# A change to a kernel

A Trainium2 kernel in Tile for eight cores. Each change is traced through the code before it is run; then its result is given, and at the end why.

## The inputs

From the reference program:

~~~python
D_MODEL = 2048
BATCH = 1
SEQ = 512
DEPTH = 1
D_CONV = D_MODEL // 2
CONV_WIDTH = 31
D_POOL = D_MODEL // 2
POOL_WINDOWS = (2, 4, 8, 16)
N_POOL_GROUPS = len(POOL_WINDOWS)
POOL_GROUP_DIM = D_POOL // N_POOL_GROUPS
N_BRANCHES = 2
D_IN_PROJ = 2 * D_CONV + D_POOL + N_BRANCHES * D_MODEL
D_FF = 5632
FFN_CONV_WIDTH = 3
PLE_DIM = 256
EPS = 1e-6
kernel_name = "hybrid_conformer_pool_gated_block"
_drawn_inputs = setup_float32
def setup_float32(seed: int = 0) -> dict:
    key = jax.random.key(0)
    ks = jax.random.split(key, 32)
    nrm = lambda k, shape, scale: jax.random.normal(k, shape, jnp.float32) * scale
    gain = lambda k, n: 1.0 + 0.01 * jax.random.normal(k, (n,), jnp.float32)
    return {
        "x": nrm(ks[0], (BATCH, SEQ, D_MODEL), 1.0),
        "p": nrm(ks[1], (DEPTH, BATCH, SEQ, PLE_DIM), 1.0),
        "mix_pre_g": gain(ks[2], D_MODEL),
        "w_in": nrm(ks[3], (D_MODEL, D_IN_PROJ), D_MODEL ** -0.5),
        "conv_a_w": nrm(ks[4], (CONV_WIDTH, D_CONV), CONV_WIDTH ** -0.5),
        "conv_a_b": nrm(ks[5], (D_CONV,), 0.01),
        "ln_a_g": gain(ks[6], D_CONV),
        "ln_a_b": nrm(ks[7], (D_CONV,), 0.01),
        "w_a_out": nrm(ks[8], (D_CONV, D_MODEL), D_CONV ** -0.5),
        "pool_w": nrm(ks[9], (N_POOL_GROUPS, POOL_GROUP_DIM, POOL_GROUP_DIM), POOL_GROUP_DIM ** -0.5),
        "pool_scale": 1.0 + 0.1 * jax.random.normal(ks[10], (D_POOL,), jnp.float32),
        "w_b_out": nrm(ks[11], (D_POOL, D_MODEL), D_POOL ** -0.5),
        "w_o": nrm(ks[12], (D_MODEL, D_MODEL), D_MODEL ** -0.5),
        "mix_post_g": gain(ks[13], D_MODEL),
        "ffn_pre_g": gain(ks[14], D_MODEL),
        "w_up": nrm(ks[15], (D_MODEL, 2 * D_FF), D_MODEL ** -0.5),
        "conv_f_w": nrm(ks[16], (FFN_CONV_WIDTH, 2 * D_FF), FFN_CONV_WIDTH ** -0.5),
        "conv_f_b": nrm(ks[17], (2 * D_FF,), 0.01),
        "w_down": nrm(ks[18], (D_FF, D_MODEL), D_FF ** -0.5),
        "ffn_post_g": gain(ks[19], D_MODEL),
        "w_ple": nrm(ks[20], (PLE_DIM, D_MODEL), PLE_DIM ** -0.5),
        "w_ple_gate": nrm(ks[21], (D_MODEL, D_MODEL), D_MODEL ** -0.5),
        "ple_post_g": gain(ks[22], D_MODEL),
    }
def setup_float32(seed=0):
    import zlib
    import numpy as np
    out = dict(_drawn_inputs(seed))
    spreads = {}
    factors = {'mix_pre_g': 6.708,
     'conv_a_b': 23.226,
     'ln_a_g': 46.657,
     'ln_a_b': 49.544,
     'mix_post_g': 30.668,
     'ffn_pre_g': 36.441,
     'conv_f_b': 37.076,
     'ffn_post_g': 173.955,
     'ple_post_g': 200.0}
    for name, (base, spread) in spreads.items():
        noise = np.random.default_rng([zlib.crc32(name.encode()), seed]).standard_normal(out[name].shape)
        drawn = base * np.exp(spread * noise) if base else spread * noise
        out[name] = __import__('jax').numpy.asarray(drawn.astype(out[name].dtype))
    for name, factor in factors.items():
        out[name] = (out[name] * factor).astype(out[name].dtype)
    return out
def setup_inputs():
    return {k: jnp.asarray(v).astype(jnp.bfloat16) for k, v in setup_float32(0).items()}
~~~

## The kernel

This version passes the check below.

~~~python
from concourse import bass, mybir
from concourse.libnrt import logical_to_physical_core_id
from concourse.masks import make_identity
from concourse.replica_groups import get_dma_mask_from_physical
G8 = [list(range(8))]
BF = mybir.dt.bfloat16
F32 = mybir.dt.float32
F16 = mybir.dt.float16
I32 = mybir.dt.int32
ALU = mybir.AluOpType
AF = mybir.ActivationFunctionType
AX = mybir.AxisListType
EPS = 1e-6
KB = 1024
ALL = ("core_a", "core_b", "hbm")
def input_shard_spec():
    return {
        "conv_a_w": (None, ALL),
        "conv_a_b": (ALL,),
        "ln_a_g": (ALL,),
        "ln_a_b": (ALL,),
        "w_a_out": (None, ALL),
        "w_b_out": (None, ALL),
        "w_o": (ALL, None),
        "w_down": (ALL, None),
    }
def kernel(tc, ins, outs):
    nc = tc.nc
    out = outs[0][0]
    x = ins["x"][0]
    pin = ins["p"][0, 0]
    ds = bass.ds
    pid = nc.sync.partition_id()
    pid_v = nc.vector.partition_id()
    from contextlib import ExitStack
    es = ExitStack()
    cst = es.enter_context(tc.sbuf_pool(name="cst", bufs=1))
    ar = es.enter_context(tc.sbuf_pool(name="arena", bufs=1))
    agp = es.enter_context(tc.sbuf_pool(name="agp", bufs=1))
    wk = es.enter_context(tc.sbuf_pool(name="wk", bufs=2))
    psm = es.enter_context(tc.psum_pool(name="psm", bufs=7))
    pss = es.enter_context(tc.psum_pool(name="pss", bufs=1))
    def at(name, shape, off, dt=BF, **kw):
        return ar.tile(shape, dt, name=name, offset=int(off * KB), **kw)
    xt = at("xt", [128, 4, 2048], 0)
    hT = at("hT", [128, 16, 512], 50, F16)
    win_ag = at("win_ag", [128, 16, 128], 16)
    win_av = at("win_av", [128, 16, 128], 20)
    win_b = at("win_b", [128, 16, 128], 24)
    win_ga = at("win_ga", [128, 16, 256], 66)
    win_gb = at("win_gb", [128, 16, 256], 74)
    dg = at("dg", [128, 31, 32], 82)
    pg = at("pg", [128, 16, 32], 84)
    cv = at("cv", [128, 4, 512], 85, F16)
    pv = at("pv", [128, 4, 512], 105, F16)
    poolw = at("poolw", [128, 8, 256], 90)
    wb = at("wb", [128, 8, 256], 94)
    pwT = at("pwT", [128, 8, 256], 98)
    wa = at("wa", [128, 8, 256], 126)
    Wp = at("Wp", [128, 8, 256], 130)
    wo = at("wo", [128, 2, 2048], 134)
    sgt = at("sgt", [128, 2, 4, 256], 142, F16)
    E = mybir.EngineType
    es.enter_context(tc.manual_schedule(engines={E.PE, E.DVE, E.Activation, E.SP, E.Pool}))
    w_in = ins["w_in"]
    def win_load(t, base, wd):
        nc.sync.dma_start(out=t[:], in_=w_in[:, ds(pid * wd + base, wd)].rearrange("(j p) c -> p j c", p=128))
    prmA = cst.tile([16, 128], BF, name="prmA")
    prmB = cst.tile([57, 128], BF, name="prmB")
    prmC = cst.tile([44, 128], BF, name="prmC")
    def x_load(m):
        nc.sync.dma_start(out=xt[:, m, :], in_=x[m * 128:(m + 1) * 128, :])
    nc.scalar.dma_start(out=prmA[:], in_=ins["mix_pre_g"].rearrange("(r c) -> r c", c=128))
    for m in range(4):
        x_load(m)
    xo, pot, gb_ = [], [], []
    cfw = ins["conv_f_w"]
    cfb = ins["conv_f_b"]
    def gain(nm):
        t = cst.tile([128, 512], BF, name=nm)
        gb_.append(t)
        for q in range(4):
            d = nc.sync.dma_start(out=t[q * 32:(q + 1) * 32, :], in_=ins[nm][q * 512:(q + 1) * 512].partition_broadcast(32))
            if "h20" in sends:
                after(d, sends["h20"])
            yield
    def small_loads():
        for s in range(2):
            for k in range(3):
                nc.sync.dma_start(
                    out=prmC[s * 15 + k * 5:s * 15 + k * 5 + 5, :],
                    in_=cfw[k, ds(pid * 704 + s * 5632, 640)].rearrange("(r c) -> r c", c=128))
                yield
            nc.sync.dma_start(
                out=prmC[40:43, s * 64:(s + 1) * 64], in_=cfw[:, ds(pid * 704 + (s * 5632 + 640), 64)])
            yield
            nc.sync.dma_start(
                out=prmC[30 + s * 5:35 + s * 5, :],
                in_=cfb[ds(pid * 704 + s * 5632, 640)].rearrange("(r c) -> r c", c=128))
            yield
            nc.sync.dma_start(
                out=prmC[43:44, s * 64:(s + 1) * 64],
                in_=cfb[ds(pid * 704 + (s * 5632 + 640), 64)].unsqueeze(0))
            yield
        for h in range(2):
            t = cst.tile([128, 512], BF, name=f"xo{h}")
            xo.append(t)
            for q in range(4):
                nc.sync.dma_start(out=t[q * 32:(q + 1) * 32, :], in_=x[ds(pid * 32 + h * 256, 32), q * 512:(q + 1) * 512])
                yield
        yield from gain("mix_post_g")
    sends = {}
    small = small_loads()
    def some(n=3):
        for _ in range(n):
            next(small, None)
    def win_halves(t, base, order):
        for i in order:
            nc.sync.dma_start(
                out=t[:, 8 * i:8 * i + 8, :],
                in_=w_in[i * 1024:(i + 1) * 1024, ds(pid * 128 + base, 128)].rearrange("(j p) c -> p j c", p=128))
    win_halves(win_ag, 1024, (1, 0))
    win_halves(win_av, 0, (0, 1))
    some()
    win_halves(win_b, 2048, (0, 1))
    some()
    onesf = cst.tile([128, 128], F32, name="onesf")
    nc.gpsimd.memset(onesf[:], 1.0)
    warm = cst.tile([1, 1], F32, name="warm")
    nc.scalar.activation(warm[:], onesf[0:1, 0:1], AF.Sigmoid)
    nc.scalar.dma_start(out=prmB[0:16, :], in_=ins["ffn_pre_g"].rearrange("(r c) -> r c", c=128))
    nc.scalar.dma_start(out=prmB[16:47, :], in_=ins["conv_a_w"][:, :])
    nc.scalar.dma_start(out=prmB[47:48, :], in_=ins["ln_a_g"][:].unsqueeze(0))
    nc.scalar.dma_start(out=prmB[48:49, :], in_=ins["ln_a_b"][:].unsqueeze(0))
    nc.scalar.dma_start(out=prmB[49:57, :], in_=ins["pool_scale"].rearrange("(r c) -> r c", c=128))
    cab = cst.tile([1, 128], BF, name="cab")
    nc.scalar.dma_start(out=cab[:], in_=ins["conv_a_b"][:].unsqueeze(0))
    win_load(win_ga, 3072, 256)
    some()
    win_load(win_gb, 5120, 256)
    some()
    nc.sync.dma_start(out=poolw[:], in_=ins["pool_w"].rearrange("g (h p) d -> p (g h) d", p=128))
    some()
    nc.sync.dma_start(out=wb[:], in_=ins["w_b_out"].rearrange("(j p) c -> p j c", p=128))
    some()
    nc.sync.dma_start(out=wa[:], in_=ins["w_a_out"].rearrange("(j p) c -> p j c", p=128))
    some(99)
    def wo_load(k):
        return nc.sync.dma_start(out=wo[:, k, :], in_=ins["w_o"][k * 128:(k + 1) * 128, :])
    w_up = ins["w_up"]
    wup = [ar.tile([128, 4, 1408], BF, name=f"wup{kq}", offset=o * KB) for kq, o in enumerate((0, 16, 28, 39))]
    def wup_load(kq, s):
        return nc.sync.dma_start(
            out=wup[kq][:, :, s * 704:(s + 1) * 704],
            in_=w_up[kq * 512:(kq + 1) * 512, ds(pid * 704 + s * 5632, 704)].rearrange("(j p) c -> p j c", p=128))
    for i in range(2):
        wup_load(2, i)
    identf = cst.tile([128, 128], F32, name="identf")
    make_identity(nc, identf[:])
    ident = cst.tile([128, 128], BF, name="ident")
    nc.vector.tensor_copy(ident[:], identf[:])
    ident16 = cst.tile([128, 128], F16, name="ident16")
    nc.vector.tensor_copy(ident16[:], identf[:])
    sel = cst.tile([128, 2, 32], BF, name="sel")
    nc.gpsimd.memset(sel[:], 0.0)
    base16 = cst.tile([128, 16], F32, name="base16")
    nc.vector.reduce_sum(base16[:], identf[:].rearrange("p (r a) -> p a r", a=16), axis=AX.X)
    for m in range(2):
        nc.vector.tensor_copy(sel[:, m, m * 16:(m + 1) * 16], base16[:])
    base32 = cst.tile([128, 32], F32, name="base32")
    nc.vector.reduce_sum(base32[:], identf[:].rearrange("p (q t) -> p t q", t=32), axis=AX.X)
    comb = cst.tile([128, 4, 32], F32, name="comb")
    nc.vector.tensor_scalar(comb[:], base32[:].unsqueeze(1).to_broadcast([128, 4, 32]), 1.0 / 2048, None, ALU.mult)
    onesb = cst.tile([1, 128], BF, name="onesb")
    nc.gpsimd.memset(onesb[:], 1.0)
    b32h = cst.tile([128, 32], F16, name="b32h")
    nc.vector.tensor_copy(b32h[:], base32[:])
    ctab = cst.tile([128, 8, 16], F32, name="ctab")
    etab = cst.tile([128, 8, 16], F32, name="etab")
    nc.gpsimd.memset(ctab[:], 0.0)
    nc.gpsimd.memset(etab[:], 1.0)
    for g in range(4):
        w = 2 ** (g + 1)
        nc.gpsimd.memset(ctab[:, 2 * g:2 * g + 2, 0:w], 1.0 / w)
        nc.gpsimd.memset(ctab[:, 2 * g:2 * g + 2, 0:1], 1.0 / w - 1.0)
        for t in range(w - 1):
            nc.gpsimd.memset(etab[:, 2 * g:2 * g + 2, t:t + 1], float(w) / (t + 1))
    cj = cst.tile([128, 16], F32, name="cj")
    ej = cst.tile([128, 16], F32, name="ej")
    nc.vector.tensor_copy(cj[:], ctab[:].rearrange("p a b -> p (a b)")[:, ds(pid_v * 16, 16)])
    nc.vector.tensor_copy(ej[:], etab[:].rearrange("p a b -> p (a b)")[:, ds(pid_v * 16, 16)])
    mhalf = cst.tile([128, 4], F32, name="mhalf")
    nc.gpsimd.memset(mhalf[:], -0.5)
    def rsqrt_of(src, n, tag):
        ms = wk.tile([128, n], F32, name="ms" + tag)
        nc.vector.tensor_scalar(ms[:], src, EPS, None, ALU.add)
        r = wk.tile([128, n], F32, name="rs" + tag)
        nc.gpsimd.tensor_tensor(r[:], ms[:], mhalf[:, 0:n], ALU.pow)
        return r[:]
    def drain(gen):
        for _ in gen:
            pass
    def after(d, prev):
        tc.add_manual_dep(d.ins, prev.ins.name, mybir.DependencyInfo(mybir.DependencyClass.Sync, mybir.DependencyReason.DATA), reason="dma turn")
    class Exchange:
        def __init__(self, name, **dsts):
            self.dsts, self.keys = dsts, list(dsts)
            self.cm = tc.collective(replica_groups=G8, shared_outs=list(dsts.values()), sems=len(dsts), stream=name)
            self.cc = self.cm.__enter__()
        def send(self, key, src, **pattern):
            recv, dst = self.cc.sems[self.keys.index(key)], self.dsts[key]
            inc = self.cc.remote_dma_broadcast_einops(dst, src, remote_sem=recv, **pattern)
            sends[key] = self.cc.last_trigger
            self.cc.wait_inc(recv, inc, acquire=[dst])
        def gather(self, key, src):
            self.send(key, src, repeat="R p f -> S p R f")
        def alltoall(self, key, src):
            self.send(key, src, rearrange="R (S a) f -> S (R a) f")
        def close(self):
            self.cm.__exit__(None, None, None)
    sta = cst.tile([128, 8, 8], F32, name="sta")
    pall = agp.tile([128, 8, 512], F16, name="pall", offset=0)
    sal = agp.tile([128, 8, 512], F16, name="sal", offset=8 * KB)
    sall = [sal[:, 4 * h:4 * h + 4, :].rearrange("p r (s f) -> p (r s) f", s=2) for h in range(2)]
    mixer = Exchange("mixer", stats=sta[:], pld=pall[:], silu0=sall[0], silu1=sall[1])
    pA = psm.tile([128, 16], BF, name="mm")
    nc.tensor.transpose(pA[:], prmA[:], ident[0:16, 0:16])
    gT = cst.tile([128, 16], F32, name="gT")
    nc.vector.tensor_copy(gT[:], pA[:])
    junk = at("junk", [128, 2048], 102)
    junkv = at("junkv", [128, 2048], 106)
    ssx = cst.tile([128, 4], F32, name="ssx")
    sqs = []
    for m in range(4):
        hs = slice(m * 128, (m + 1) * 128)
        na = 7 if m == 3 else 6
        for j0, n, on_act in ((16 - na, na, True), (0, 8, False), (8, 8 - na, False)):
            tp = psm.tile([128, n, 128], BF, name="mm")
            for i in range(n):
                nc.tensor.transpose(tp[:, i, :], xt[:, m, (j0 + i) * 128:(j0 + i + 1) * 128], ident[:])
            if on_act:
                for i in range(n):
                    nc.scalar.activation(hT[:, j0 + i, hs], tp[:, i, :], AF.Copy, scale=gT[:, j0 + i:j0 + i + 1])
            else:
                nc.vector.tensor_tensor(
                    hT[:, j0:j0 + n, hs], tp[:], gT[:, j0:j0 + n].unsqueeze(2).to_broadcast([128, n, 128]), ALU.mult)
    for m in range(1):
        sq = at(f"sq{m}", [128, 2048], 134 + 8 * m, F32)
        nc.gpsimd.tensor_tensor(sq[:], xt[:, m, :], xt[:, m, :], ALU.mult)
        for w in (1024, 512, 256):
            nc.gpsimd.tensor_tensor(sq[:, 0:w], sq[:, 0:w], sq[:, w:2 * w], ALU.add)
        sqs.append(sq)
    for m in (2, 3, 1, 0):
        if m < 1:
            nc.vector.reduce_sum(ssx[:, m:m + 1], sqs[m][:, 0:256], axis=AX.X)
        elif m < 3:
            nc.scalar.activation(junk[:], xt[:, m, :], AF.Square, accum_out=ssx[:, m:m + 1])
        else:
            nc.vector.scalar_tensor_tensor(junkv[:], xt[:, m, :], 1.0, xt[:, m, :], ALU.mult, ALU.mult, accum_out=ssx[:, m:m + 1])
    msx = cst.tile([128, 4], F32, name="msx")
    nc.vector.tensor_scalar(msx[:], ssx[:], 1.0 / 2048, None, ALU.mult)
    rx = rsqrt_of(msx[:], 4, "x")
    rdiag = at("rdiag", [128, 4, 128], 118, F32)
    for m in range(4):
        nc.vector.tensor_scalar(rdiag[:, m, :], identf[:], rx[:, m:m + 1], None, ALU.mult)
    def proj(wt, c0, ks=range(16)):
        ps = psm.tile([128, 512], F32, name="mm")
        for i, k in enumerate(ks):
            nc.tensor.matmul(ps[:], wt[:, k, c0:c0 + 128], hT[:, k, :], start=(i == 0), stop=(i == 15))
        return ps
    pB = psm.tile([128, 57], BF, name="mm")
    nc.tensor.transpose(pB[:], prmB[:], ident[0:57, 0:57])
    prm = cst.tile([128, 57], F32, name="prm")
    nc.vector.tensor_copy(prm[:], pB[:])
    g2T = prm[:, 0:16]
    ps_g = proj(win_ag, 0, [*range(9, 16), *range(9)])
    ps_v = proj(win_av, 0)
    nc.vector.tensor_tensor(dg[:], base32[:].unsqueeze(1).to_broadcast([128, 31, 32]), prm[:, 16:47].unsqueeze(2).to_broadcast([128, 31, 32]), ALU.mult)
    nc.vector.tensor_tensor(pg[:], base32[:].unsqueeze(1).to_broadcast([128, 16, 32]), cj[:].unsqueeze(2).to_broadcast([128, 16, 32]), ALU.mult)
    prb = pss.tile([128, 512], F32, name="st")
    for m in range(4):
        nc.tensor.matmul(prb[:, m * 128:(m + 1) * 128], onesf[:], rdiag[:, m, :], start=True, stop=True)
    rb = at("rb", [128, 512], 123, F32)
    nc.vector.tensor_copy(rb[:], prb[:])
    tg = wk.tile([128, 512], F32, name="f2k", bufs=3)
    nc.vector.tensor_tensor(tg[:], ps_g[:], rb[:], ALU.mult)
    sg = at("sg", [128, 512], 112, F16)
    nc.scalar.activation(sg[:], tg[:], AF.Sigmoid)
    tv = at("tv", [128, 512], 113, F16)
    nc.vector.tensor_tensor(tv[:], ps_v[:], rb[:], ALU.mult)
    abuf = at("abuf", [128, 544], 116, F16)
    nc.gpsimd.memset(abuf[:, 0:30], 0.0)
    nc.vector.tensor_tensor(abuf[:, 30:542], tv[:], sg[:], ALU.mult)
    ps_b = proj(win_b, 0)
    ub = at("ub", [128, 528], 102, F16)
    nc.gpsimd.memset(ub[:, 0:16], 0.0)
    nc.vector.tensor_tensor(ub[:, 16:528], ps_b[:], rb[:], ALU.mult)
    tpf = {}
    def fold_t(g):
        for dh in range(2):
            tpf[g, dh] = tp = psm.tile([128, 2, 128], BF, name="mm")
            for ch in range(2):
                nc.tensor.transpose(tp[:, ch, :], poolw[:, g * 2 + ch, dh * 128:(dh + 1) * 128], ident[:])
    def fold_e(g):
        for dh in range(2):
            i = g * 2 + dh
            nc.scalar.activation(pwT[:, i, :], tpf[g, dh][:].rearrange("p a b -> p (a b)"), AF.Copy, scale=prm[:, 49 + i:50 + i])
    def taps(wt, src, n, off):
        acc = [psm.tile([128, 512], F32, name="mm") for _ in range(4)]
        for t in range((n + 3) // 4):
            for i in range(4):
                for j in range(4):
                    k = 4 * t + j
                    if k < n:
                        o = off(k)
                        nc.tensor.matmul(
                            acc[i][32 * j:32 * j + 32, :], wt[32 * i:32 * i + 32, k, :], src[32 * i:32 * i + 32, o:o + 512],
                            start=(t == 0), stop=(k + 4 >= n), tile_position=(32 * i, 32 * j))
        return acc
    def evac4(dst, acc):
        for i in range(4):
            if i % 2:
                nc.scalar.copy(dst[:, i, :], acc[i][:])
            else:
                nc.vector.tensor_copy(dst[:, i, :], acc[i][:])
    psg = {}
    def gate_mm(h, i, nt, ks=range(16)):
        hs = slice(h * 256, (h + 1) * 256)
        if ks[0] == 0:
            psg[h, i, nt] = psm.tile([128, 256], F32, name="mm")
        for k in ks:
            nc.tensor.matmul(psg[h, i, nt][:], (win_ga, win_gb)[i][:, k, nt * 128:(nt + 1) * 128], hT[:, k, hs], start=(k == 0), stop=(k == 15))
    def gate_ev(h, i, nt):
        tg = wk.tile([128, 256], F32, name="c3", bufs=4)
        nc.vector.tensor_tensor(tg[:], psg[h, i, nt][:], rb[:, h * 256:(h + 1) * 256], ALU.mult)
        nc.scalar.activation(sgt[:, h, 2 * i + nt, :], tg[:], AF.Sigmoid)
    evac4(cv, taps(dg, abuf, 31, lambda k: k))
    gate_mm(0, 0, 0)
    pc2 = [psm.tile([128, 2, 128], F32, name="mm") for _ in range(2)]
    pc = [pc2[m // 2][:, m % 2, :] for m in range(4)]
    stl = cst.tile([128, 8], F32, name="stl")
    for m in range(4):
        nc.tensor.matmul(pc[m], onesb[:], cab[:], start=True, stop=False)
        for i in range(4):
            nc.tensor.matmul(pc[m][:, 32 * i:32 * i + 32], cv[:, i, m * 128:(m + 1) * 128], b32h[:], start=False, stop=(i == 3))
        if m % 2:
            nc.vector.reduce_sum(stl[:, m - 1:m + 1], pc2[m // 2][:], axis=AX.X)
    for m in range(4):
        junk2 = wk.tile([128, 512], BF, name="junk2", bufs=1)
        nc.scalar.activation(junk2[:, 0:128], pc[m], AF.Square, accum_out=stl[:, 4 + m:5 + m])
    mixer.gather("stats", stl[:])
    after(wo_load(0), sends["stats"])
    acc = taps(pg, ub, 16, lambda k: 16 - k)
    gate_ev(0, 0, 0)
    evac4(pv, acc)
    gate_mm(0, 0, 1)
    gate_ev(0, 0, 1)
    def pool_out():
        po = psm.tile([128, 512], F32, name="mm")
        for i in range(4):
            nc.tensor.matmul(po[32 * i:32 * i + 32, :], b32h[:], pv[:, i, :], start=True, stop=True, tile_position=(0, 32 * i))
        pld = at("pld", [128, 512], 121, F16)
        m16 = wk.tile([128, 16], F32, name="m16")
        nc.vector.tensor_tensor(m16[:], po[:, 0:16], ub[:, 16:32], ALU.add)
        nc.scalar.copy(pld[:, 16:512], po[:, 16:512])
        nc.vector.tensor_tensor(m16[:], m16[:], ej[:], ALU.mult)
        nc.vector.tensor_tensor(pld[:, 0:16], m16[:], ub[:, 16:32], ALU.subtract)
        mixer.gather("pld", pld[:])
    def ln_stats():
        sm = cst.tile([128, 8], F32, name="sm")
        nc.vector.reduce_sum(sm[:], sta[:].rearrange("p r s -> p s r"), axis=AX.X)
        mu = cst.tile([128, 4], F32, name="mu")
        nc.vector.tensor_scalar(mu[:], sm[:, 0:4], 1.0 / 1024, None, ALU.mult)
        mu2 = cst.tile([128, 4], F32, name="mu2")
        nc.vector.tensor_tensor(mu2[:], mu[:], mu[:], ALU.mult)
        var = cst.tile([128, 4], F32, name="var")
        nc.vector.scalar_tensor_tensor(var[:], sm[:, 4:8], 1.0 / 1024, mu2[:], ALU.mult, ALU.subtract)
        nc.vector.tensor_scalar(var[:], var[:], 0.0, None, ALU.max)
        rl = rsqrt_of(var[:], 4, "l")
        nb = cst.tile([128, 2], F32, name="nb")
        nc.vector.scalar_tensor_tensor(nb[:], mu[:, 2:4], -1.0, rl[:, 2:4], ALU.mult, ALU.mult)
        zt = at("zt", [128, 4, 128], 120, F16)
        for m in range(4):
            if m < 2:
                nc.vector.tensor_scalar(zt[:, m, :], pc[m], mu[:, m:m + 1], rl[:, m:m + 1], ALU.subtract, ALU.mult)
            else:
                nc.scalar.activation(zt[:, m, :], pc[m], AF.Identity, bias=nb[:, m - 2:m - 1], scale=rl[:, m:m + 1])
        return zt
    def fold_mm(g):
        ps = psm.tile([128, 2, 256], F32, name="mm")
        for ch in range(2):
            for dh in range(2):
                nc.tensor.matmul(ps[:, ch, :], pwT[:, g * 2 + dh, ch * 128:(ch + 1) * 128], wb[:, g * 2 + dh, :], start=(dh == 0), stop=(dh == 1))
        if g < 2:
            nc.vector.tensor_copy(Wp[:, g * 2:g * 2 + 2, :], ps[:])
        else:
            nc.scalar.copy(Wp[:, g * 2:g * 2 + 2, :], ps[:])
    pool_out()
    after(wo_load(1), sends["pld"])
    for g in range(2):
        fold_t(g)
        fold_e(g)
    gate_mm(0, 1, 0)
    for g in range(2, 4):
        fold_t(g)
        fold_e(g)
    zt = ln_stats()
    gate_mm(0, 1, 1)
    gate_ev(0, 1, 0)
    lng, lnb = prm[:, 47:48], prm[:, 48:49]
    salu = at("salu", [128, 512], 122, F16)
    tpz = []
    for h in range(2):
        tp = psm.tile([128, 2, 128], F16, name="mm")
        for m in range(2):
            nc.tensor.transpose(tp[:, m, :], zt[:, 2 * h + m, :], ident16[:])
        tpz.append(tp)
    for h in range(2):
        zz = tpz[h][:].rearrange("p a b -> p (a b)")
        sz = wk.tile([128, 256], F16, name="b1k", bufs=5)
        nc.scalar.activation(sz[:], zz, AF.Sigmoid, bias=lnb, scale=lng)
        hz = wk.tile([128, 256], F16, name="b1k", bufs=5)
        nc.vector.tensor_scalar(hz[:], zz, lng, lnb, ALU.mult, ALU.add)
        nc.vector.tensor_tensor(salu[:, h * 256:(h + 1) * 256], hz[:], sz[:], ALU.mult)
        mixer.gather(f"silu{h}", salu[:, h * 256:(h + 1) * 256])
    mixer.close()
    gate_ev(0, 1, 1)
    pC = psm.tile([128, 44], BF, name="mm")
    nc.tensor.transpose(pC[:], prmC[:], ident[0:44, 0:44])
    prc = cst.tile([128, 44], F32, name="prc")
    nc.vector.tensor_copy(prc[:], pC[:])
    for g in range(4):
        fold_mm(g)
    for a in ((0, 0), (0, 1), (3, 0)):
        after(wup_load(*a), sends["silu1"])
    wpg = [at(f"wpg{k}", [128, 2048], o) for k, o in enumerate([106 + 4 * i for i in range(10)] + [58 + 4 * i for i in range(6)])]
    def wpg_load(k):
        return nc.sync.dma_start(out=wpg[k][:], in_=ins["w_ple_gate"][k * 128:(k + 1) * 128, :])
    flip = [0]
    def evac(dst, src):
        flip[0] ^= 1
        if flip[0]:
            nc.vector.tensor_copy(dst, src)
        else:
            nc.scalar.copy(dst, src)
    def weave(main, side, slots):
        for i, _ in enumerate(main):
            if i in slots:
                next(side, None)
        drain(side)
    def reduce_m(po, rc, m):
        for q in range(4):
            nc.tensor.matmul(po[q * 32:(q + 1) * 32, :], sel[:, m, :], rc[m][:, q * 512:(q + 1) * 512],
                             start=(m == 0), stop=(m == 1), tile_position=(0, q * 32))
    def reduce8(rc):
        po = psm.tile([128, 512], F32, name="mm")
        for m in range(2):
            reduce_m(po, rc, m)
        return po
    def row_ss(src):
        ss = wk.tile([128, 1], F32, name="ss")
        jk = wk.tile([128, 512], BF, name="junk2", bufs=1)
        nc.scalar.activation(jk[:], src, AF.Square, accum_out=ss[:])
        return ss
    def row_rstd(ss):
        pt = pss.tile([128, 1], F32, name="st")
        n = ss.shape[-1]
        for c in range(n):
            nc.tensor.matmul(pt[:], comb[:].rearrange("p q t -> p (q t)"), ss[:, c:c + 1], start=(c == 0), stop=(c == n - 1))
        return rsqrt_of(pt[:], 1, "n")
    mTs, t1s, t2s = ({h: wk.tile([128, 2, 256], F16, name=n) for h in range(2)} for n in ("mT", "t1", "t2"))
    psy = {}
    def yb_mm(h, nt, rs=range(8)):
        if rs[0] == 0:
            psy[h, nt] = psm.tile([128, 256], F32, name="mm")
        for r in rs:
            nc.tensor.matmul(psy[h, nt][:], Wp[:, r, nt * 128:(nt + 1) * 128], pall[:, r, h * 256:(h + 1) * 256], start=(r == 0), stop=(r == 7))
    def yb_ev(h, nt):
        nc.vector.tensor_tensor(t2s[h][:, nt, :], psy[h, nt][:], sgt[:, h, 2 + nt, :], ALU.mult)
    def ya_mm(h, nt):
        psy[h, nt] = pya = psm.tile([128, 256], F32, name="mm")
        for r in range(8):
            nc.tensor.matmul(pya[:], wa[:, r, nt * 128:(nt + 1) * 128], sall[h][:, r, :], start=(r == 0), stop=(r == 7))
    def ya_ev(h, nt):
        nc.vector.tensor_tensor(t1s[h][:, nt, :], psy[h, nt][:], sgt[:, h, nt, :], ALU.mult)
        nc.vector.tensor_tensor(
            mTs[h][:, nt, :].rearrange("p (m s a) -> p s m a", m=2, s=8),
            t1s[h][:, nt, :].rearrange("p (s m a) -> p s m a", m=2, s=8),
            t2s[h][:, nt, :].rearrange("p (s m a) -> p s m a", m=2, s=8), ALU.add)
    bigo = [at(f"bigo{h}", [128, 2, 2048], 82 - 16 * h, F16) for h in range(2)]
    def o_part(h, m):
        groups = ((0, 1, 2, 3),) if m == 0 else ((0, 1), (2, 3))
        for chs in groups:
            ps = {ch: psm.tile([128, 512], F32, name="mm") for ch in chs}
            for k in range(2):
                for ch in chs:
                    nc.tensor.matmul(ps[ch][:], mTs[h][:, k, m * 128:(m + 1) * 128], wo[:, k, ch * 512:(ch + 1) * 512], start=(k == 0), stop=(k == 1))
            for ch in chs:
                evac(bigo[h][:, m, ch * 512:(ch + 1) * 512], ps[ch][:])
            if m:
                xo_.alltoall(f"o{h}{m}{chs[0] // 2}", bigo[h][:, m, chs[0] * 512:(chs[0] + 2) * 512])
        if not m:
            xo_.alltoall(f"o{h}{m}", bigo[h][:, m, :])
    halo = cst.tile([128, 11, 2], F32, name="halo")
    acts = {}
    order = [0, 5, 1, 6, 2, 7, 3, 8, 4, 9, 10]
    ready = []
    def prep():
        i = len(ready)
        if i < 22:
            ps = psm.tile([128, 512], F32, name="mm")
            if i < 11:
                nc.vector.memset(ps[:, 0:2], 0.0)
            else:
                nc.vector.tensor_copy(ps[:, 0:2], halo[:, order[i - 11], :])
            ready.append(ps)
    def second():
        gate_mm(1, 0, 1)
        gate_ev(1, 0, 0)
        gate_mm(1, 1, 0, range(8))
        gate_ev(1, 0, 1)
        yield
        gate_mm(1, 1, 0, range(8, 16))
        gate_ev(1, 1, 0)
        yield
        gate_mm(1, 1, 1)
        yb_mm(1, 0, range(4))
        gate_ev(1, 1, 1)
        yield
        yb_mm(1, 0, range(4, 8))
        yb_mm(1, 1)
        yield
        yield
        yb_ev(1, 0)
        yb_ev(1, 1)
        ya_mm(1, 0)
        ya_ev(1, 0)
        ya_mm(1, 1)
        ya_ev(1, 1)
        o_part(1, 0)
        for _ in range(2):
            prep()
        o_part(1, 1)
    rcv_o = {h: [at(f"rcvo{h}{m}", [128, 2048], 90 + 8 * h + 4 * m, F16) for m in range(2)] for h in range(2)}
    h2a = {0: at("h2a0", [128, 8, 512], 112, F16)}
    def pieces(nm, rc):
        return {f"{nm}0": rc[0][:], **{f"{nm}1{c}": rc[1][:, c * 1024:(c + 1) * 1024] for c in range(2)}}
    xo_ = Exchange("o", **pieces("o0", rcv_o[0]), **pieces("o1", rcv_o[1]), h20=h2a[0][:])
    xh = {0: xo_}
    x1 = {}
    def norm1(h):
        po = reduce8(rcv_o[h])
        ss = row_ss(po[:])
        yield
        r = row_rstd(ss)
        pg = wk.tile([128, 512], F32, name="f2k", bufs=3)
        nc.vector.tensor_tensor(pg[:], po[:], gb_[0][:], ALU.mult)
        xx = cst.tile([128, 512], F32, name=f"x1_{h}")
        nc.vector.scalar_tensor_tensor(xx[:], pg[:], r, xo[h][:], ALU.mult, ALU.add)
        x1[h] = xx
        ss = row_ss(xx[:])
        yield
        r2 = row_rstd(ss)
        yield
        hh = wk.tile([128, 512], F16, name="b1k", bufs=5)
        nc.vector.tensor_scalar(hh[:], xx[:], r2, None, ALU.mult)
        yield
        tp = psm.tile([128, 4, 4, 32], F16, name="mm")
        for b in range(4):
            nc.tensor.transpose(tp[:, b].rearrange("p q t -> p (q t)"), hh[:, b * 128:(b + 1) * 128], ident16[:])
        hm = wk.tile([128, 4, 4, 32], F16, name="b1k", bufs=5)
        nc.vector.tensor_tensor(hm[:], tp[:], g2T.rearrange("p (q b) -> p b q", b=4).unsqueeze(3).to_broadcast([128, 4, 4, 32]), ALU.mult)
        xh[h].gather(f"h2{h}", hm[:].rearrange("p b q t -> p (b q t)"))
    gate_mm(1, 0, 0)
    for mm, ev in ((yb_mm, yb_ev), (ya_mm, ya_ev)):
        for i in range(2):
            mm(0, i)
            ev(0, i)
    for i in range(2):
        o_part(0, i)
    for a in ((3, 1), (1, 0), (1, 1)):
        after(wup_load(*a), sends["o011"])
    weave(second(), norm1(0), (0, 1, 2, 3, 4))
    for g in ("ffn_post_g", "ple_post_g"):
        drain(gain(g))
    for h in range(2):
        t = cst.tile([32, 256], BF, name=f"po{h}")
        nc.sync.dma_start(out=t[:], in_=pin[ds(pid * 32 + h * 256, 32), :])
        pot.append(t)
    xo_.close()
    h2a[1] = agp.tile([128, 8, 512], F16, name="h2a1", offset=0)
    xh[1] = Exchange("h", h21=h2a[1][:])
    def both(*gens):
        for g in gens:
            yield from g
    def merged(gen, k):
        for i, _ in enumerate(gen):
            if i != k:
                yield
    def up(h):
        acts[h] = act = at(f"act{h}", [128, 6, 256], 11 if h == 0 else 146)
        hv = h2a[h][:].rearrange("p r (b q t) -> p r b q t", b=4, q=4)
        for i, j in enumerate(order):
            while len(ready) < min(22, h * 11 + i + 3):
                prep()
            ps = ready[h * 11 + i]
            for k in range(16):
                wt = wup[k // 4][:, k % 4, :]
                rhs = hv[:, :, k % 4, k // 4, :]
                if j < 10:
                    c0 = j * 128 if j < 5 else 704 + (j - 5) * 128
                    nc.tensor.matmul(ps[:, 2:258], wt[:, c0:c0 + 128], rhs, start=(k == 0), stop=(k == 15))
                else:
                    for s in range(2):
                        c0 = 640 + 704 * s
                        nc.tensor.matmul(ps[64 * s:64 * s + 64, 2:258], wt[:, c0:c0 + 64], rhs, start=(k == 0), stop=(k == 15), tile_position=(0, 64 * s))
            yield
            if h == 0:
                nc.vector.tensor_copy(halo[:, j, :], ps[:, 256:258])
            if j < 10:
                cw = [prc[:, (j // 5) * 15 + k * 5 + j % 5:(j // 5) * 15 + k * 5 + j % 5 + 1] for k in range(3)]
                cb = prc[:, 30 + j:31 + j]
            else:
                cw = [prc[:, 40 + k:41 + k] for k in range(3)]
                cb = prc[:, 43:44]
            c3 = wk.tile([128, 256], F32, name="c3", bufs=4)
            nc.scalar.activation(c3[:], ps[:, 2:258], AF.Identity, bias=cb, scale=cw[2])
            late.append((act, j, ps, cw, c3))
            if len(late) > 1:
                taps3(*late.pop(0))
    late = []
    gls = []
    def taps3(act, j, ps, cw, c3):
        nc.vector.scalar_tensor_tensor(c3[:], ps[:, 1:257], cw[1], c3[:], ALU.mult, ALU.add)
        nc.vector.scalar_tensor_tensor(c3[:], ps[:, 0:256], cw[0], c3[:], ALU.mult, ALU.add)
        if j < 5:
            gl = wk.tile([128, 256], F32, name="gl")
            nc.scalar.activation(gl[:], c3[:], AF.Gelu_apprx_tanh)
            gls.append(gl)
        elif j < 10:
            nc.vector.tensor_tensor(
                act[:, j - 5, :].rearrange("p (m s a) -> p s m a", m=2, s=8),
                gls.pop(0)[:].rearrange("p (s m a) -> p s m a", m=2, s=8),
                c3[:].rearrange("p (s m a) -> p s m a", m=2, s=8), ALU.mult)
        else:
            gl = wk.tile([128, 256], F32, name="gl")
            nc.scalar.activation(gl[0:64, :], c3[0:64, :], AF.Gelu_apprx_tanh)
            for i in range(2):
                nc.vector.tensor_tensor(
                    act[64 * i:64 * i + 64, 5, :].rearrange("p (m s a) -> p s m a", m=2, s=8),
                    gl[0:64, :].rearrange("p (s m a) -> p s m a", m=2, s=8),
                    c3[64:128, :].rearrange("p (s m a) -> p s m a", m=2, s=8), ALU.mult)
    weave(up(0), merged(norm1(1), 2), (1, 2, 4, 5))
    xh[1].close()
    wd = at("wd", [128, 6, 2048], 82)
    wdl = [
        nc.sync.dma_start(out=wd[:, 0:3, :], in_=ins["w_down"][0:384, :].rearrange("(j p) c -> p j c", p=128)),
        nc.sync.dma_start(out=wd[:, 3:5, :], in_=ins["w_down"][384:640, :].rearrange("(j p) c -> p j c", p=128)),
        *(nc.sync.dma_start(out=wd[64 * i:64 * i + 64, 5, :], in_=ins["w_down"][640:704, :]) for i in range(2)),
    ]
    wple = at("wple", [128, 2, 2048], 50)
    wdl.append(nc.sync.dma_start(out=wple[:], in_=ins["w_ple"].rearrange("(j p) c -> p j c", p=128)))
    for d in wdl + [wpg_load(k) for k in range(16)]:
        after(d, sends["h21"])
    drain(up(1))
    taps3(*late.pop(0))
    rcv_f = {}
    def down(h):
        rcv_f[h] = [at(f"rcvf{h}{m}", [128, 2048], 16 + 20 * h + 4 * m) for m in range(2)]
        xf = Exchange(f"f{h}", **pieces(f"f{h}", rcv_f[h]))
        big = at(f"bigf{h}", [128, 2, 2048], 28 * h)
        for m in range(2):
            ps = []
            for ch in range(4):
                ps.append(psm.tile([128, 512], F32, name="mm"))
                p = slice(64 * (ch % 2), 64 * (ch % 2) + 64)
                nc.tensor.matmul(ps[ch][:], acts[h][p, 5, m * 128:(m + 1) * 128], wd[p, 5, ch * 512:(ch + 1) * 512], start=True, stop=False, tile_position=(p.start, 0))
            for ch in range(4):
                for k in range(5):
                    nc.tensor.matmul(ps[ch][:], acts[h][:, k, m * 128:(m + 1) * 128], wd[:, k, ch * 512:(ch + 1) * 512], start=False, stop=(k == 4))
                yield
                evac(big[:, m, ch * 512:(ch + 1) * 512], ps[ch][:])
                if m and ch % 2:
                    xf.alltoall(f"f{h}{m}{ch // 2}", big[:, m, (ch - 1) * 512:(ch + 1) * 512])
            if not m:
                xf.alltoall(f"f{h}{m}", big[:, m, :])
        xf.close()
    def ple_p(h):
        tpp = psm.tile([128, 2, 32], BF, name="mm")
        for k in range(2):
            nc.tensor.transpose(tpp[:, k, :], pot[h][:, k * 128:(k + 1) * 128], ident[0:32, 0:32])
        pT = wk.tile([128, 2, 32], BF, name="pT")
        nc.vector.tensor_copy(pT[:], tpp[:])
        yield
        pp = psm.tile([128, 512], F32, name="mm")
        for k in range(2):
            for q in range(4):
                nc.tensor.matmul(pp[q * 32:(q + 1) * 32, :], pT[:, k, :], wple[:, k, q * 512:(q + 1) * 512], start=(k == 0), stop=(k == 1), tile_position=(0, q * 32))
        ppt = at(f"ppt{h}", [128, 512], 24 + 2 * h, F32)
        nc.scalar.copy(ppt[:], pp[:])
        pps[h] = ppt
    pps = {}
    x2s = {}
    def norm2(h):
        pf = psm.tile([128, 512], F32, name="mm")
        reduce_m(pf, rcv_f[h], 0)
        yield
        reduce_m(pf, rcv_f[h], 1)
        ss = row_ss(pf[:])
        yield
        r = row_rstd(ss)
        pg = wk.tile([128, 512], F32, name="f2k", bufs=3)
        nc.vector.tensor_tensor(pg[:], pf[:], gb_[1][:], ALU.mult)
        yield
        x2b = wk.tile([128, 512], F16, name="b1k", bufs=5)
        nc.vector.scalar_tensor_tensor(x2b[:], pg[:], r, x1[h][:], ALU.mult, ALU.add)
        yield
        tp = psm.tile([128, 4, 128], F16, name="mm")
        for b in range(4):
            nc.tensor.transpose(tp[:, b, :], x2b[:, b * 128:(b + 1) * 128], ident16[:])
        x2T = wk.tile([128, 4, 4, 32], F16, name="b1k", bufs=5)
        (nc.scalar.copy if h else nc.vector.tensor_copy)(x2T[:].rearrange("p b q t -> p b (q t)"), tp[:])
        x2s[h] = x2T
        nc.vector.scalar_tensor_tensor(x1[h][:], pg[:], r, x1[h][:], ALU.mult, ALU.add)
        yield
    pes = {}
    def ple(h):
        w = 512 >> h
        pes[h] = [psm.tile([128, w], F32, name="mm") for _ in range(1 + h)]
        for c, pe in enumerate(pes[h]):
            for k in range(16):
                for q in range(4):
                    nc.tensor.matmul(pe[q * 32:(q + 1) * 32, :], x2s[h][:, k % 4, k // 4, :], wpg[k][:, q * 512 + c * w:q * 512 + c * w + w], start=(k == 0), stop=(k == 15), tile_position=(0, q * 32))
                yield
    def finish(h):
        n = 1 + h
        cs = [slice(c * (512 // n), (c + 1) * (512 // n)) for c in range(n)]
        sp = wk.tile([128, 512], F32, name="f2k", bufs=3)
        e = wk.tile([128, 512], F32, name="f2k", bufs=3)
        ss = wk.tile([128, n], F32, name="ss2")
        jk = wk.tile([128, 512], BF, name="junk2", bufs=1)
        eg = wk.tile([128, 512], F32, name="f2k", bufs=3)
        for i, c in enumerate(cs):
            nc.scalar.activation(sp[:, c], pes[h][i][:], AF.Sigmoid)
            if n == 1:
                yield
            nc.vector.tensor_tensor(e[:, c], pps[h][:, c], sp[:, c], ALU.mult)
            if n == 1:
                yield
            if i == 0:
                nc.scalar.activation(jk[:, c], e[:, c], AF.Square, accum_out=ss[:, 0:1])
        if n == 2:
            jv = wk.tile([128, 256], BF, name="junkv2", bufs=1)
            nc.vector.scalar_tensor_tensor(jv[:], e[:, cs[1]], 1.0, e[:, cs[1]], ALU.mult, ALU.mult, accum_out=ss[:, 1:2])
        yield
        r = row_rstd(ss)
        nc.vector.tensor_tensor(eg[:], e[:], gb_[2][:], ALU.mult)
        dst = evs[h]
        nc.vector.scalar_tensor_tensor(dst[:, 0, :], eg[:], r, x1[h][:], ALU.mult, ALU.add)
        ps = [slice(i * (128 // n), (i + 1) * (128 // n)) for i in range(n)]
        recv = cc.sems[h:h + n]
        for arm in tc.SwitchCoreId([mybir.EngineType.Pool], n=256):
            me = arm.logical % 8
            first = arm.logical - me
            to = logical_to_physical_core_id(first, arm.pa.node_id)
            if me:
                for p, sem in zip(ps, recv):
                    cc.remote_dma(
                        dst[p, me, :], dst[p, 0, :], remote_sem=sem, pid=to % 8, routing_id=arm.pa.rid,
                        dma_engine_mask=get_dma_mask_from_physical(arm.pa.phys, to))
            else:
                inc = sum(get_dma_mask_from_physical(logical_to_physical_core_id(first + r, arm.pa.node_id), to).bit_count() for r in range(1, 8))
                cc.wait_entry_barrier(synchronizes=[])
                for p, sem in zip(ps, recv):
                    cc.wait_inc(sem, inc, acquire=[dst[p]])
        for q in range(4):
            eng = nc.scalar if q > 1 and h else nc.sync
            o = out[h * 256:(h + 1) * 256, q * 512:(q + 1) * 512].rearrange("(r t) f -> t r f", t=32)
            eng.dma_start(out=o, in_=dst[q * 32:(q + 1) * 32, :, :])
    nc.scalar.activation(warm[:], onesf[0:1, 0:1], AF.Sigmoid)
    weave(down(0), both(ple_p(0), ple_p(1)), (2, 3, 4, 5))
    weave(down(1), norm2(0), (0, 1, 3, 4, 5))
    evs = [t[:].bitcast(BF) for t in (sal, h2a[1])]
    with tc.collective(replica_groups=G8, shared_outs=evs, sems=3) as cc:
        p0, n1, f0, p1 = ple(0), norm2(1), finish(0), ple(1)
        def go(gen, n):
            for _ in range(n):
                next(gen, None)
        go(p0, 1)
        go(n1, 1)
        go(p0, 8)
        go(n1, 1)
        go(p0, 3)
        go(n1, 1)
        drain(p0)
        go(f0, 1)
        go(n1, 1)
        go(f0, 1)
        drain(n1)
        go(f0, 1)
        go(p1, 5)
        drain(f0)
        drain(p1)
        drain(finish(1))
    es.close()
~~~

## The check

Each version is built for the chip and then run in the instruction-level simulator with its race detector on. The run must end, and the outputs must be finite and agree with the reference within bounds. A version can fail by a data race, a semaphore race, a deadlock, NaN or inf, wrong values, a read of memory that it has not written, or a refusal by the build. The simulator fills memory that was never written with NaN and refuses most reads of bytes that still belong to an earlier tile. Tile gives a tile its slot at its first write; tiles of one tag take their slots in the order in which the code first writes them, while other ready work may be reordered; a deadlock over slots is found when the kernel is built.

## Change 1, to the kernel above

~~~diff
--- before.py
+++ after.py
@@ -171,8 +171,9 @@
     nc.vector.reduce_sum(base32[:], identf[:].rearrange("p (q t) -> p t q", t=32), axis=AX.X)
     comb = cst.tile([128, 4, 32], F32, name="comb")
     nc.vector.tensor_scalar(comb[:], base32[:].unsqueeze(1).to_broadcast([128, 4, 32]), 1.0 / 2048, None, ALU.mult)
-    onesb = cst.tile([1, 128], BF, name="onesb")
-    nc.gpsimd.memset(onesb[:], 1.0)
+    oneb = cst.tile([128, 128], BF, name="oneb")
+    nc.gpsimd.memset(oneb[:], 1.0)
+    onesb = oneb[0:1, :]
     b32h = cst.tile([128, 32], F16, name="b32h")
     nc.vector.tensor_copy(b32h[:], base32[:])
     ctab = cst.tile([128, 8, 16], F32, name="ctab")
@@ -260,9 +261,13 @@
     msx = cst.tile([128, 4], F32, name="msx")
     nc.vector.tensor_scalar(msx[:], ssx[:], 1.0 / 2048, None, ALU.mult)
     rx = rsqrt_of(msx[:], 4, "x")
-    rdiag = at("rdiag", [128, 4, 128], 118, F32)
-    for m in range(4):
-        nc.vector.tensor_scalar(rdiag[:, m, :], identf[:], rx[:, m:m + 1], None, ALU.mult)
+    rhl = cst.tile([128, 2, 4], BF, name="rhl")
+    nc.vector.tensor_copy(rhl[:, 0, :], rx)
+    nc.vector.tensor_tensor(rhl[:, 1, :], rx, rhl[:, 0, :], ALU.subtract)
+    rdiag = at("rdiag", [128, 2, 4, 128], 118)
+    for i in range(2):
+        nc.vector.tensor_tensor(
+            rdiag[:, i], ident[:].unsqueeze(1).to_broadcast([128, 4, 128]), rhl[:, i, :].unsqueeze(2).to_broadcast([128, 4, 128]), ALU.mult)
     def proj(wt, c0, ks=range(16)):
         ps = psm.tile([128, 512], F32, name="mm")
         for i, k in enumerate(ks):
@@ -278,8 +283,8 @@
     nc.vector.tensor_tensor(dg[:], base32[:].unsqueeze(1).to_broadcast([128, 31, 32]), prm[:, 16:47].unsqueeze(2).to_broadcast([128, 31, 32]), ALU.mult)
     nc.vector.tensor_tensor(pg[:], base32[:].unsqueeze(1).to_broadcast([128, 16, 32]), cj[:].unsqueeze(2).to_broadcast([128, 16, 32]), ALU.mult)
     prb = pss.tile([128, 512], F32, name="st")
-    for m in range(4):
-        nc.tensor.matmul(prb[:, m * 128:(m + 1) * 128], onesf[:], rdiag[:, m, :], start=True, stop=True)
+    for i in range(2):
+        nc.tensor.matmul(prb[:], oneb[:], rdiag[:, i].rearrange("p m t -> p (m t)"), start=(i == 0), stop=(i == 1))
     rb = at("rb", [128, 512], 123, F32)
     nc.vector.tensor_copy(rb[:], prb[:])
     tg = wk.tile([128, 512], F32, name="f2k", bufs=3)
@@ -340,7 +345,7 @@
     pc = [pc2[m // 2][:, m % 2, :] for m in range(4)]
     stl = cst.tile([128, 8], F32, name="stl")
     for m in range(4):
-        nc.tensor.matmul(pc[m], onesb[:], cab[:], start=True, stop=False)
+        nc.tensor.matmul(pc[m], onesb, cab[:], start=True, stop=False)
         for i in range(4):
             nc.tensor.matmul(pc[m][:, 32 * i:32 * i + 32], cv[:, i, m * 128:(m + 1) * 128], b32h[:], start=False, stop=(i == 3))
         if m % 2:
@@ -356,7 +361,7 @@
     gate_mm(0, 0, 1)
     gate_ev(0, 0, 1)
     def pool_out():
-        po = psm.tile([128, 512], F32, name="mm")
+        po = pss.tile([128, 512], F32, name="st")
         for i in range(4):
             nc.tensor.matmul(po[32 * i:32 * i + 32, :], b32h[:], pv[:, i, :], start=True, stop=True, tile_position=(0, 32 * i))
         pld = at("pld", [128, 512], 121, F16)
@@ -401,12 +406,13 @@
         fold_t(g)
         fold_e(g)
     gate_mm(0, 1, 0)
-    for g in range(2, 4):
-        fold_t(g)
-        fold_e(g)
+    fold_t(2)
+    fold_e(2)
     zt = ln_stats()
     gate_mm(0, 1, 1)
     gate_ev(0, 1, 0)
+    fold_t(3)
+    fold_e(3)
     lng, lnb = prm[:, 47:48], prm[:, 48:49]
     salu = at("salu", [128, 512], 122, F16)
     tpz = []
@@ -704,22 +710,34 @@
     def norm2(h):
         pf = psm.tile([128, 512], F32, name="mm")
         reduce_m(pf, rcv_f[h], 0)
+        x1b = wk.tile([128, 512], F16, name="b1k", bufs=5)
+        nc.vector.tensor_copy(x1b[:], x1[h][:])
         yield
         reduce_m(pf, rcv_f[h], 1)
         ss = row_ss(pf[:])
+        tp = [psm.tile([128, 128], F32, name="mm")[:] for _ in range(4)] if h else None
         yield
         r = row_rstd(ss)
         pg = wk.tile([128, 512], F32, name="f2k", bufs=3)
         nc.vector.tensor_tensor(pg[:], pf[:], gb_[1][:], ALU.mult)
-        yield
-        x2b = wk.tile([128, 512], F16, name="b1k", bufs=5)
-        nc.vector.scalar_tensor_tensor(x2b[:], pg[:], r, x1[h][:], ALU.mult, ALU.add)
-        yield
-        tp = psm.tile([128, 4, 128], F16, name="mm")
+        if not h:
+            tq = psm.tile([128, 4, 128], F32, name="mm")
+            tp = [tq[:, b, :] for b in range(4)]
+        for b in range(4 * h):
+            nc.tensor.matmul(tp[b], x1b[:, b * 128:(b + 1) * 128], ident16[:], start=True, stop=False)
+        yield
+        pr = wk.tile([128, 512], F16, name="b1k", bufs=5)
+        nc.vector.tensor_scalar(pr[:, 0:256], pg[:, 0:256], r, None, ALU.mult)
+        nc.scalar.activation(pr[:, 256:512], pg[:, 256:512], AF.Copy, scale=r)
+        yield
         for b in range(4):
-            nc.tensor.transpose(tp[:, b, :], x2b[:, b * 128:(b + 1) * 128], ident16[:])
+            if not h:
+                nc.tensor.matmul(tp[b], x1b[:, b * 128:(b + 1) * 128], ident16[:], start=True, stop=False)
+            nc.tensor.matmul(tp[b], pr[:, b * 128:(b + 1) * 128], ident16[:], start=False, stop=True)
         x2T = wk.tile([128, 4, 4, 32], F16, name="b1k", bufs=5)
-        (nc.scalar.copy if h else nc.vector.tensor_copy)(x2T[:].rearrange("p b q t -> p b (q t)"), tp[:])
+        for b in range(4):
+            evac = nc.scalar.copy if b % 2 else nc.vector.tensor_copy
+            evac(x2T[:, b].rearrange("p q t -> p (q t)"), tp[b])
         x2s[h] = x2T
         nc.vector.scalar_tensor_tensor(x1[h][:], pg[:], r, x1[h][:], ALU.mult, ALU.add)
         yield
@@ -728,9 +746,10 @@
         w = 512 >> h
         pes[h] = [psm.tile([128, w], F32, name="mm") for _ in range(1 + h)]
         for c, pe in enumerate(pes[h]):
-            for k in range(16):
+            for i in range(16):
+                k = i // 4 + i % 4 * 4
                 for q in range(4):
-                    nc.tensor.matmul(pe[q * 32:(q + 1) * 32, :], x2s[h][:, k % 4, k // 4, :], wpg[k][:, q * 512 + c * w:q * 512 + c * w + w], start=(k == 0), stop=(k == 15), tile_position=(0, q * 32))
+                    nc.tensor.matmul(pe[q * 32:(q + 1) * 32, :], x2s[h][:, k % 4, k // 4, :], wpg[k][:, q * 512 + c * w:q * 512 + c * w + w], start=(i == 0), stop=(i == 15), tile_position=(0, q * 32))
                 yield
     def finish(h):
         n = 1 + h
@@ -757,8 +776,9 @@
         nc.vector.tensor_tensor(eg[:], e[:], gb_[2][:], ALU.mult)
         dst = evs[h]
         nc.vector.scalar_tensor_tensor(dst[:, 0, :], eg[:], r, x1[h][:], ALU.mult, ALU.add)
-        ps = [slice(i * (128 // n), (i + 1) * (128 // n)) for i in range(n)]
-        recv = cc.sems[h:h + n]
+        np = 1 + 3 * h
+        ps = [slice(i * (128 // np), (i + 1) * (128 // np)) for i in range(np)]
+        recv = cc.sems[h:h + np]
         for arm in tc.SwitchCoreId([mybir.EngineType.Pool], n=256):
             me = arm.logical % 8
             first = arm.logical - me
@@ -774,14 +794,14 @@
                 for p, sem in zip(ps, recv):
                     cc.wait_inc(sem, inc, acquire=[dst[p]])
         for q in range(4):
-            eng = nc.scalar if q > 1 and h else nc.sync
+            eng = nc.scalar if q % 2 and h else nc.sync
             o = out[h * 256:(h + 1) * 256, q * 512:(q + 1) * 512].rearrange("(r t) f -> t r f", t=32)
             eng.dma_start(out=o, in_=dst[q * 32:(q + 1) * 32, :, :])
     nc.scalar.activation(warm[:], onesf[0:1, 0:1], AF.Sigmoid)
     weave(down(0), both(ple_p(0), ple_p(1)), (2, 3, 4, 5))
     weave(down(1), norm2(0), (0, 1, 3, 4, 5))
     evs = [t[:].bitcast(BF) for t in (sal, h2a[1])]
-    with tc.collective(replica_groups=G8, shared_outs=evs, sems=3) as cc:
+    with tc.collective(replica_groups=G8, shared_outs=evs, sems=5) as cc:
         p0, n1, f0, p1 = ple(0), norm2(1), finish(0), ple(1)
         def go(gen, n):
             for _ in range(n):
~~~

### Trace

1. Hunks in order.
 - `oneb` [128,128] BF replaces the one-row `onesb`, which becomes a view of row 0.
 - `rhl` (BF high and low parts of `rx`) is new. `rdiag` becomes BF [128,2,4,128] at 118 KB.
 - `prb` is built by two N=512 matmuls instead of four fp32 ones.
 - The `onesb` operand loses its `[:]`.
 - `po` in `pool_out` moves from tag "mm" to "st".
 - `fold_t(3)`/`fold_e(3)` move after `ln_stats` and `gate_ev(0, 1, 0)`.
 - `norm2` replaces add-then-transpose by accumulating two identity matmuls per block, with new `x1b` and `pr` under "b1k" and `tp` fp32.
 - `ple` permutes its k order.
 - `finish` sends four pieces for h=1, alternates output queues, and the collective takes 5 semaphores.

2. Do `rhl` and `rdiag` compute the same numbers? `rx` is fp32 [128,4]. `rhl[:, 0, :]` is its BF rounding and `rhl[:, 1, :]` the remainder, written by DVE before the two multiplies read them. `rdiag[:, i]` is [128,4,128], and both broadcasts have that shape. Size: 2·4·128·2 = 2048 B, so 118 to 120 KB as before; `zt` at 120 is untouched. Both DVE inputs start at partition 0.

3. The `prb` matmul has K=128, M=128, N=512 fp32, one bank exactly. i=0 starts and i=1 accumulates over the same columns, so column (m,t) sums the high and low parts of r for row t of block m. About 16 bits of mantissa survive. `oneb` is fully memset on Pool beforehand. `onesb` is an AP of one partition and matches `cab` at K=1. `onesf` still serves `warm`.

4. Does the "st" tag, with one buffer, block? Its first writes in order are `prb`, `po`, then each `pt`. `prb` is released by the `rb` copy, long before `pool_out`. `po` is read by the DVE add and the ACT copy inside `pool_out`; the next "st" writer is `row_rstd` in `norm1`, far later. No cycle. The DVE and ACT reads of one bank are of one tensor, the pair that Tile serializes.

5. Do seven "mm" banks suffice around the moved fold? At `fold_t(2)` the live tiles are pc2 (2), psg(0,1,0) (1) and fold tiles; those of g=0 and g=1 are released by `fold_e`, already issued on ACT. `ln_stats` then frees pc2, `gate_mm(0, 1, 1)` takes one, and `gate_ev(0, 1, 0)` frees one. `fold_t(3)` takes 2 and `tpz` takes 2: at most 5. `fold_mm(3)` reads `pwT` rows 6 and 7 after `fold_e(3)` wrote them; `pwT` at 98 to 102 KB and `poolw` at 90 to 94 are not reused earlier in the code.

6. `norm2(0)`: four accumulation groups share the bank of `tq`, each opening with start=True. Could one start clear another group's bits mid-sum? The Trainium skill's PSUM page says a first_mm clears the bits of the whole bank × quadrants, not the data. The loop issues x1b start then pr stop for b=0, then b=1, so each group is complete before the next start. Block 0's sum remains as data. Nothing is lost.

7. `norm2(1)`: the starts run `for b in range(4 * h)`, all four before any `pr` matmul, so four groups are open together. Here `tp` is four separate [128,128] tiles, each padded to a bank. No shared zero region, so the later start=False adds to x1b's transpose. This one would have failed in a single bank; the conditional allocation closes it.

8. Banks at that moment: pes[0] 1, `pf` 1, `tp` 4 = 6 of 7. `pf` is released by the `pg` multiply, `pes[0]` by the sigmoid in `finish(0)`, and `tp` by the evacuations in `drain(n1)`, all issued before ple(1) takes 2. For h=0 `tq` is first written at weave slot 5, with at most 4 `ps` tiles in use and `pf` already consumed.

9. Yields: the old `norm2` had five and the new one has five (after reduce 0, after `row_ss`, after `pg`, after `pr`, at the end). The slots (0,1,3,4,5) and every `go(n1, 1)` still line up; `x2s[1]` exists before `p1` starts, and `x2s[0]` before `ple(0)`.

10. "b1k" has 5 slots. First writes run x1b0, pr0, x2T0, x1b1, pr1, x2T1. When x2T1 is written, x1b0, pr0, x1b1 and x2T0 have been consumed by PE; the live one is pr1. "f2k" order is pg1, sp0, e0, then eg0 only in `drain(f0)`, after the last read of pg1. No cycle.

11. Values and operands: x1b.T @ nothing else than identity gives the transpose; pr.T adds r·pg. Together they equal the old transposed sum, with fp16 rounding of each term; magnitudes around hundreds fit. `activation(... AF.Copy, scale=r)` takes a [128,1] fp32 scale as the `hT` code does. The local names `evac` and `np` shadow only inside their functions. `x1[h]` is overwritten after `x1b` is copied, a dependency Tile tracks. DVE and ACT evacuating `tq` in one bank are again serialized.

12. `ple`: i=0..3 gives k=0,4,8,12; i=7 gives k=13; i=15 gives k=15. All sixteen appear once, and start/stop follow i.

13. `finish`: h=0 uses sems[0:1]; h=1 has np=4, slices of 32 partitions, and `cc.sems[1:5]`; five exist. Each semaphore receives one DMA from each of 7 peers and is waited for the same `inc` from the engine masks, which depend on the cores and not the row count. For h=1 each `dst[p]` acquire matches one q read by the output DMA. Column halves still use n.

14. Space per partition: arena 149 KiB = 152576; agp 16384; cst about 16288 plus 32 for `rhl` (`oneb` costs what `onesb` did); wk about 25984 with no new tag. The sum is 211264 against about 212,800. It fits.

15. No fault has been found. The riskiest new access is the set of overlapping accumulation groups in `norm2(1)`, closed by `tp = [psm.tile([128, 128], F32, name="mm")[:] for _ in range(4)] if h else None`. The four-piece remote send leaves a small residual risk. The forecast is that the version passes.

Verdict before the run: it passes the check (chance of passing: 85 in 100).

### Result

The version passed the check.

## Why change 1 passed

A near version deadlocked:

~~~text
concourse.bass_interp.DeadlockException: Deadlock detected!
Tile mm_2074 (needed by I-2075, InstMatmult from kernel.py::683) is waiting for a slot of tag 'mm' (without tag= or offset=, a tile's tag is its name) of pool 'psm' (bufs=7); all of that tag's slots are held by mm_2037, mm_2038, mm_2039, mm_2040, mm_2068, mm_2070, mm_2072.
If the tiles on a line above must be live at the same time, raise bufs= for their tag or give some of them another tag.
Core 0, ins I-2076, InstMatmult from kernel.py::686 deadlocked waiting for instruction I-2075, InstMatmult from kernel.py::683 to start in instruction I-2076
[cut]
~~~

From that version to this one:

~~~diff
--- before.py
+++ after.py
@@ -716,11 +716,14 @@
         reduce_m(pf, rcv_f[h], 1)
         ss = row_ss(pf[:])
-        tp = [psm.tile([128, 128], F32, name="mm") for _ in range(4)]
+        tp = [psm.tile([128, 128], F32, name="mm")[:] for _ in range(4)] if h else None
         yield
         r = row_rstd(ss)
         pg = wk.tile([128, 512], F32, name="f2k", bufs=3)
         nc.vector.tensor_tensor(pg[:], pf[:], gb_[1][:], ALU.mult)
-        for b in range(4):
-            nc.tensor.matmul(tp[b][:], x1b[:, b * 128:(b + 1) * 128], ident16[:], start=True, stop=False)
+        if not h:
+            tq = psm.tile([128, 4, 128], F32, name="mm")
+            tp = [tq[:, b, :] for b in range(4)]
+        for b in range(4 * h):
+            nc.tensor.matmul(tp[b], x1b[:, b * 128:(b + 1) * 128], ident16[:], start=True, stop=False)
         yield
         pr = wk.tile([128, 512], F16, name="b1k", bufs=5)
@@ -729,9 +732,11 @@
         yield
         for b in range(4):
-            nc.tensor.matmul(tp[b][:], pr[:, b * 128:(b + 1) * 128], ident16[:], start=False, stop=True)
+            if not h:
+                nc.tensor.matmul(tp[b], x1b[:, b * 128:(b + 1) * 128], ident16[:], start=True, stop=False)
+            nc.tensor.matmul(tp[b], pr[:, b * 128:(b + 1) * 128], ident16[:], start=False, stop=True)
         x2T = wk.tile([128, 4, 4, 32], F16, name="b1k", bufs=5)
         for b in range(4):
             evac = nc.scalar.copy if b % 2 else nc.vector.tensor_copy
-            evac(x2T[:, b].rearrange("p q t -> p (q t)"), tp[b][:])
+            evac(x2T[:, b].rearrange("p q t -> p (q t)"), tp[b])
         x2s[h] = x2T
         nc.vector.scalar_tensor_tensor(x1[h][:], pg[:], r, x1[h][:], ALU.mult, ALU.add)
~~~

The deadlock is over PSUM slots while `weave(down(1), norm2(0), (0, 1, 3, 4, 5))` runs: `psm` has 7 "mm" slots. `down` opens four `ps` tiles for m=1 before its first yield of that half, i=4.

In the near version `norm2(0)` had already written four `tp` tiles at i=3. They are released only after the `pr` matmuls and evacuations at i=5. Four plus four is eight. The message fits: held mm_2037 to mm_2040 are consecutive, as the list comprehension for `tp` makes them, and nothing else in this weave makes four "mm" tiles in a row. mm_2068, mm_2070, mm_2072 and the waiting mm_2074 alternate with matmuls, as `ps.append(...)` does. The fourth `ps` then waits for `tp`, whose release needs matmuls placed later in the PE stream.

The passing version uses `tq = psm.tile([128, 4, 128], F32, name="mm")` for h=0 and moves its first matmul to i=5. By then `pf` is consumed and the m=1 `ps` tiles number at most four, so at most five slots are needed. One bank is sound because each start is followed by its own stop. The PSUM skill page's rule that a first_mm clears the bits of the whole bank × quadrants forbids interleaving these groups, which each start on all 128 partitions. For h=1 the four banks remain, with `pes[0]` and `pf`: six of seven. The slot rule comes from the message.

The trace in hindsight. The forecast was right. Step 8 decided it: `tq` first written at weave slot 5 with at most four `ps` tiles in use, and `pes[0]`, `pf` and four `tp` making six of seven for h=1. Steps 6 and 7 correctly separate the one-bank case from the four-bank case. Step 14's sum, 152576 + 16384 + 16320 + 25984 = 211264, holds. The trace did not count what four `tp` banks for h=0 would have cost, and step 15 ranked the bit-clearing risk above the slot count. The result settles the doubts about slots, space and semaphores in the simulator; no run on a chip is shown.

To carry over. When a woven generator splits one PSUM tile into several, count its tiles from first write to evacuation against the other generator's tiles opened between those yields, for each call separately. If they are merged into one bank, check that each accumulation group ends before the next start in the same bank × quadrant.
